# A change to a kernel

A Trainium2 kernel in raw Bass. Each change is traced through the code before it is run; then its result is given, and at the end why.

## The inputs

From the reference program:

~~~python
D_MODEL = 1024
BATCH = 1
SEQ = 256
DEPTH = 1
CHUNK = 64
D_MIX = D_MODEL
N_GROUPS = 4
GROUP_W = D_MIX // N_GROUPS
HEAD_DIM = 64
FOX_HEADS = GROUP_W // HEAD_DIM
FOX_DH = HEAD_DIM
Q_BLOCK = 128
FOX_BIAS_INIT = 2.0
GDN_HEADS = GROUP_W // HEAD_DIM
GDN_DK = HEAD_DIM
GDN_DV = HEAD_DIM
GDN_CONV = 4
HG_HEADS = GROUP_W // HEAD_DIM
HG_DK = HEAD_DIM
HG_DV = HEAD_DIM
HG_KW = HG_HEADS * HG_DK
GLA_HEADS = GROUP_W // HEAD_DIM
GLA_DV = HEAD_DIM
GLA_DK = HEAD_DIM // 2
GLA_KW = GLA_HEADS * GLA_DK
GLA_RANK = 16
GLA_NORM = 16.0
LA_BLOCK = 16
D_FF = ((8 * D_MODEL // 3 + 255) // 256) * 256
FFN_CONV = 3
EPS = 1e-6
IN_SIZES = (
    3 * GROUP_W, FOX_HEADS,
    3 * GROUP_W, GDN_HEADS, GDN_HEADS, GROUP_W,
    HG_KW, HG_KW, GROUP_W, GROUP_W,
    2 * GLA_KW, GROUP_W, GLA_RANK, GROUP_W,
)
IN_COLS = sum(IN_SIZES)
A_HEADS = 8
A_HEAD_DIM = 64
A_WIDTH = A_HEADS * A_HEAD_DIM
MOBA_BLOCK = 256
MOBA_TOPK = 3
MOBA_Q_CHUNK = 32
B_HEADS = 8
B_NOPE = 64
B_ROPE = 32
def setup_inputs(seed=0):
    out = dict(first_inputs(seed))
    for name, value in second_inputs(seed + 1).items():
        if name != "x":
            out[name + "_2"] = value
    return out
def setup_inputs(seed=0):
    import zlib
    import numpy as np
    out = dict(_drawn_inputs(seed))
    spreads = {}
    factors = {'fox_b_f': 19.006,
     'gla_b_gk': 4.737,
     'ffn_conv_b': 4.253,
     'mix_norm_g_2': 8.0,
     'q_norm_g_2': 8.0,
     'kv_norm_g_2': 8.0,
     'ffn_norm_g_2': 43.766,
     'final_norm_g_2': 7.497}
    for name, (base, spread) in spreads.items():
        noise = np.random.default_rng([zlib.crc32(name.encode()), seed]).standard_normal(out[name].shape)
        drawn = base * np.exp(spread * noise) if base else spread * noise
        out[name] = jnp.asarray(drawn.astype(out[name].dtype))
    for name, factor in factors.items():
        out[name] = (out[name] * factor).astype(out[name].dtype)
    return out
~~~

## The kernel

This version passes the check below. Parts that the changes do not touch are left out, as marked.

~~~python
import itertools
import math
import numpy as np
import concourse.bass as bass
from concourse import mybir
F32 = mybir.dt.float32
F16 = mybir.dt.float16
I32 = mybir.dt.int32
U32 = mybir.dt.uint32
ALU = mybir.AluOpType
ACT = mybir.ActivationFunctionType
AX = mybir.AxisListType
# ... lines 13 to 20 left out
ROUND = 12582912.0
SLOT = 2048
NSLOTS = 5
NG = 32
# ... lines 25 to 37 stand in the diff
ROWS_OUT = [max(0, min(NG, n - 90)) for n in range(128)]
ROW_GELU = 90
OPENINGS = {4: 0, 5: 0, 6: 0, 8: 1, 9: 1, 10: 1, 13: 2, 14: 2, 15: 2, 16: 2}
W_UP = 64.0
# ... lines 42 to 44 left out
X_UP = 16.0
# ... lines 46 to 136 left out
class Banks:
# ... lines 138 to 143 left out
    def take(self, pe, *use, hold=False, counted=True, evictions=1):
        b = self.order.pop(0)
        if not hold:
            self.order.append(b)
        if self.uses[b]:
            pe.wait_ge(self.emptied[b], self.uses[b])
        self.uses[b] += evictions
        self.fills[b] += counted
        self.of[use] = (b, self.uses[b], self.fills[b])
        return self.tiles[b]
# ... lines 154 to 157 left out
    def fill(self, *use):
        return self.filled[self.of[use][0]]
    def empty(self, *use):
        return self.emptied[self.of[use][0]]
    def full(self, *use):
        b, _, n = self.of[use]
        return self.filled[b], n
    def free(self, *use):
        b, n, _ = self.of[use]
        return self.emptied[b], n
    def left(self, *use):
        b, n, _ = self.of[use]
# ... lines 170 to 172 left out
        self.t, self.at, self.end = tensor, at, end
    def take(self, *shape):
        n = int(np.prod(shape))
        assert self.at + n <= self.end, (self.at, n, self.end)
        ap = self.t[:, self.at:self.at + n]
        self.at += n
        if len(shape) == 2:
            return ap.rearrange("p (a b) -> p a b", a=shape[0])
        if len(shape) == 3:
            return ap.rearrange("p (a b c) -> p a b c", a=shape[0], b=shape[1])
        return ap
class Memory:
    pass
def memory(nc):
# ... lines 187 to 193 left out
    m.HT = sbuf("HT", 2 * D)[:, :].rearrange("p (c n) -> p c n", c=8)
# ... lines 195 to 201 left out
    def halves(at):
        return t[:, at:at + 1024].bitcast(F16)
# ... lines 204 to 240 left out
        for _ in range(2):
# ... lines 242 to 263 left out
    first = Arena(t, a.at, END)
# ... lines 265 to 267 left out
    lent = Arena(m.ring, 2 * SLOT, 5 * SLOT)
# ... lines 269 to 274 left out
        at = lent.at
        m.Kl[n] = []
        for _ in range(2):
# ... lines 278 to 291 left out
    m.ang, m.kk, m.posf = a.take(2, 48), a.take(2, 48), a.take(2)
# ... lines 293 to 324 left out
    ht = m.HT.rearrange("p c n -> p (c n)")
# ... lines 326 to 330 left out
    def f16(ap, *shape):
        ap = ap.bitcast(F16)
        if len(shape) == 2:
            return ap.rearrange("p (a b) -> p a b", a=shape[0])
        if len(shape) == 3:
            return ap.rearrange("p (a b c) -> p a b c", a=shape[0], b=shape[1])
        if len(shape) == 4:
            return ap.rearrange("p (a b c d) -> p a b c d", a=shape[0], b=shape[1], c=shape[2])
        return ap
    spare = m.ring[:, 4 * SLOT:5 * SLOT]
    lent = m.ring[:, 3 * SLOT:4 * SLOT]
    m.answers = t[:, 0:128 * NT].rearrange("p (j n) -> p j n", n=NT)
    at0, _ = CONST_AT["causal"]
    a = Arena(m.cst, at0, NCONST)
    m.xh, m.xl = (f16(a.take(1024), 8, 256) for _ in range(2))
    late = [a.take(512), small[:, 0:512]]
    m.late = [x_.rearrange("p (j n) -> p j n", j=2) for x_ in late]
    m.Wh, m.Wl = ([f16(x_[:, 256 * k:256 * (k + 1)], 2, 256) for k in range(2)]
                  for x_ in (t[:, 32768:33280], small[:, 512:1024]))
    m.slots16 = f16(small[:, 512:1024], 4, 256)
# ... lines 351 to 357 stand in the diff
    g = Arena(t, 128 * NT, 32768)
    m.h_rows = g.take(1024)
    m.row_sums = m.h_rows
    m.fetched = [g.take(1024) for _ in range(3)]
    g = Arena(t, 33792, END)
    m.row_at = g.take(NG).bitcast(U32)
    m.row_gate, m.row_dots, m.row_sel = (g.take(NG) for _ in range(3))
    a = Arena(t, 16384, 128 * NT)
# ... lines 366 to 392 left out
    a, _ = COL_AT[name]
# ... lines 394 to 398 left out
    at = FIRST_AT[name]
# ... lines 400 to 418 left out
class Loads:
    def __init__(self, d, ring, s):
        self.ring, self.s = ring, s
        self.src, self.at = [], {}
# ... lines 423 to 451 left out
        self.before = [max((j for j in range(i) if self.k[j] == k), default=None) for i, k in enumerate(self.k)]
    def slot(self, i):
        k = self.k[i]
        n = math.prod(self.src[i].shape[1:])
        return self.ring[:, k * SLOT:k * SLOT + n]
# ... lines 457 to 461 left out
    def landed(self, i):
        return self.s[f"slot{self.k[i]}_landed"], 16 * self.nth[i]
# ... lines 464 to 476 left out
    for _ in by_turns(*gens):
# ... lines 478 to 482 left out
    for i, _ in enumerate(first):
# ... lines 484 to 489 left out
    for n, _ in enumerate(gdn):
        for _ in range(2 if n < 18 else 1):
            next(side, None)
    for _ in side:
# ... lines 494 to 498 left out
        for _ in range({"behind": 1, "front": 0, "between": 1 + last}[place]):
            for attention in steps:
                next(attention, None)
        for _ in range(n):
            next(filler)
        for _ in range({"behind": 0, "front": 2, "between": 1 - last}[place]):
# ... lines 505 to 507 left out
    for _ in range(3):
        next(conv)
    for _ in range(4):
        next(first)
    run(conv)
UN = 1.0 / (W_UP * X_UP)
UN_Y = 1.0 / (W_UP * ACT_UP)
SPLIT_OF = {"w_up": 0, "w_down": 22, "w_in2": 33, "w_a": 49, "w_b": 51, "w_out2": 53, "w_query": 57}
def tensor_program(k):
    pe, s, m, ps, ld = k.nc.tensor, k.s, k.m, k.ps, k.ld
    ident, ones = K(m, "ident"), K(m, "ones")
    HT = m.HT
# ... lines 520 to 522 left out
    def norm_tile(n, t):
        for q in range(2):
# ... lines 525 to 529 left out
            tr.then_inc(ps.fill("norm", n, t, q), 1)
# ... lines 531 to 544 left out
    def project_split(name, hT, widths, first, order, chunks=8):
        for g, t in order:
# ... lines 547 to 549 left out
            for c in range(chunks):
                j = first + chunks // 4 * g + c // 4
                if t == 0 and c % 4 == 0:
                    pe.wait_ge(s["split_lo"], j + 1)
                mov = [x_.rearrange("p (c n) -> p c n", n=w)[:, c % 4, :] for x_ in k.split_buffer(j, 4 * w)]
                mm = three(b[:, 0:w], [x_[:, c, ts_] for x_ in hT], mov, c == 0, c == chunks - 1)
            mm.then_inc(ps.fill(name, g, t), 1)
            yield
    def project_pieces(name, hT, widths, first, chunks=8, buffer=k.split_buffer, split=s["split_lo"]):
# ... lines 559 to 690 left out
        for n, (src, at) in enumerate(((m.kn, 1), (m.kb, 1), (m.qn, 2), (m.qi, 2))):
# ... lines 692 to 882 left out
    def fox():
# ... lines 884 to 892 left out
        for i0 in range(2):
# ... lines 894 to 900 left out
            mm.then_inc(ps.fill("fox_c", i0), 1)
# ... lines 902 to 910 left out
    first = project_pieces("proj", (m.h0h, m.h0l), FIRST_GROUPS, 2, 8, k.first_buffer, s["first_lo"])
# ... lines 912 to 919 left out
    def out_half(half, t, g):
# ... lines 921 to 924 left out
        if t == 0:
            pe.wait_ge(*ld.landed(i))
# ... lines 927 to 929 left out
        if half:
            mm.then_inc(ps.fill("out", g, t), 1)
# ... lines 932 to 956 left out
    for q in range(11):
        pe.wait_ge(s["split_lo"], SPLIT_OF["w_down"] + q + 1)
# ... lines 959 to 979 left out
        for n, _ in enumerate(heads_done):
# ... lines 981 to 984 left out
    def latent():
# ... lines 986 to 993 left out
        for t in range(2):
            for i in range(2):
# ... lines 996 to 999 left out
                mm.then_inc(ps.fill("lat_q", t, i), 1)
        yield
        for t in range(2):
            for i in range(2):
                b = ps.take(pe, "lat_kv", t, i)
                pe.matmul(b[:, :], m.cT[:, 2, t * 128:(t + 1) * 128], m.wkv[:, 512 * i:512 * i + 512],
                          start=True, stop=True).then_inc(ps.fill("lat_kv", t, i), 1)
# ... lines 1007 to 1025 left out
        for n, _ in enumerate(pieces):
# ... lines 1027 to 1039 left out
    pe.wait_ge(s["h_split"], 6)
    for _ in range(2):
# ... lines 1042 to 1044 left out
    pe.wait_ge(s["h_split"], 8)
    for _ in range(4):
# ... lines 1047 to 1049 left out
    fill = filler()
# ... lines 1051 to 1057 left out
    for _ in range(3):
# ... lines 1059 to 1068 left out
    next(out2)
# ... lines 1070 to 1073 left out
    sk = ld.slot(ld.at["sub"]).rearrange("p (b n) -> p b n", b=16)
    for t in range(2):
        for q4 in range(4):
            b = ps.take(pe, "sub", t, q4)
            if (t, q4) == (0, 0):
                pe.wait_ge(*ld.landed(ld.at["sub"]))
                for i in range(8):
                    pe.wait_ge(*ps.free("query", i))
            for i in range(4):
                kk = 4 * q4 + i
# ... lines 1084 to 1103 stand in the diff
                           (m.xh[:, c, NG:256], m.xl[:, c, NG:256]), c == 0, c == 7, between if 8 * j + c >= 4 else None)
        mm.then_inc(ps.fill("u", q), 1)
        for _ in between:
            pass
    def slots(t):
# ... lines 1109 to 1112 left out
        pe.transpose(b[:, 256:384], m.slot_gate[t].rearrange("p h k -> p (h k)"),
                     ident).then_inc(ps.fill("slots", t), 1)
    def gates(g):
        oh1, oh2 = m.oh1[g % 2], m.oh2[g % 2]
        for hf in range(2):
# ... lines 1118 to 1120 left out
            for i in range(4):
                for part in range(2):
                    mm = pe.matmul(b[:, i * 128:(i + 1) * 128], oh1[:, 2 * hf + i // 2, :, i % 2],
                                   oh2[:, part, 2 * hf + i // 2, :, i % 2],
                                   start=(part == 0), stop=(part == 1))
                    if (i, part) == (3, 1):
# ... lines 1127 to 1141 stand in the diff
                for odd in range(2):
                    c = 2 * i + odd
                    mm = three(acc[i][:, odd * 256:odd * 256 + NT], (w_h[:, j, c, :], w_l[:, j, c, :]),
                               (m.Wh[q % 2][:, j, 0:NT], m.Wl[q % 2][:, j, 0:NT]), (q, j, odd) == (0, 0, 0),
# ... lines 1146 to 1152 stand in the diff
        for t in range(2):
            rows = min(128, NT - 128 * t)
            for c in (2 * i, 2 * i + 1):
                tr = pe.transpose(ps.tile("fin", t, i // 2)[0:rows, (c % 4) * 128:(c % 4 + 1) * 128],
                                  m.acc_kept[:, c, 128 * t:128 * t + rows], ident)
            if i % 2:
                tr.then_inc(ps.fill("fin", t, i // 2), 1)
    for q in range(62):
        expert_out_ready(q)
        expert_out(q, range(4)).then_inc(s["v_done"], 1)
    for i in range(4):
# ... lines 1164 to 1166 left out
        mm.then_inc(s["v_done"], 1)
        if i == 0:
# ... lines 1169 to 1172 left out
            pe.wait_ge(s["rows_used"], 2 * NG)
# ... lines 1174 to 1179 left out
def vector_program(k):
    nv, s, m, ps, ld = k.nc.vector, k.s, k.m, k.ps, k.ld
# ... lines 1182 to 1192 left out
    def variance(name, ap, scale):
        nv.tensor_scalar(ap, ap, scale, EPS, ALU.mult, ALU.add).then_inc(s["variance"], 1)
        variances[0] += 1
        k.power[name] = variances[0]
    def evict(use, dst, src, scale=None):
# ... lines 1198 to 1200 left out
        else:
            nv.tensor_scalar(dst, src, scale, None, ALU.mult).then_inc(ps.empty(*use), 1)
# ... lines 1203 to 1221 left out
    def h_lo(n, t):
        hi, lo = ((m.hh, m.hl), (m.hh2, m.hl2), (m.xh, m.xl))[n - 1]
        for q in range(2):
            at = (slice(None), slice(4 * q, 4 * q + 4), slice(t * 128, (t + 1) * 128))
            nv.wait_ge(s["h_high"], 4 * (n - 1) + 2 * t + q + 1)
            nv.scalar_tensor_tensor(out=lo[at], in0=m.HT[at], scalar=X_UP, in1=hi[at],
                                    op0=ALU.mult, op1=ALU.subtract).then_inc(s["h_split"], 1)
    def split_lo(j):
# ... lines 1230 to 1233 left out
        nv.scalar_tensor_tensor(out=lo, in0=ld.slot(i), scalar=W_UP, in1=hi,
                                op0=ALU.mult, op1=ALU.subtract).then_inc(s["split_lo"], 1)
# ... lines 1236 to 1241 left out
    def out_norm(p, gain, at, gated, parts=2):
# ... lines 1243 to 1264 left out
        nv.scalar_tensor_tensor(out=dst, in0=x, scalar=-1.0, in1=x, op0=ALU.mult,
                                op1=ALU.min).then_inc(s["soft_in"], 1)
    def log_sigmoid(n, dst, x):
        nv.wait_ge(s["soft_ln"], n)
        return nv.scalar_tensor_tensor(out=dst, in0=x, scalar=0.0, in1=dst, op0=ALU.min, op1=ALU.subtract)
    def attention(p, n_heads, scale, base, lag=1, parts=1):
# ... lines 1271 to 1323 left out
    def first_lo(i):
# ... lines 1325 to 1327 left out
        nv.scalar_tensor_tensor(out=lo, in0=ld.slot(j), scalar=W_UP, in1=hi,
                                op0=ALU.mult, op1=ALU.subtract).then_inc(s["first_lo"], 1)
    def first_h_lo(t):
        for q in range(2):
            at = (slice(None), slice(4 * q, 4 * q + 4), slice(t * 128, (t + 1) * 128))
            nv.wait_ge(s["first_h_high"], 2 * t + q + 1)
            nv.scalar_tensor_tensor(out=m.h0l[at], in0=m.HT[at], scalar=X_UP, in1=m.h0h[at],
                                    op0=ALU.mult, op1=ALU.subtract).then_inc(s["first_h_split"], 1)
    taps = C(m, "gconv", 8, 16)
    nv.tensor_scalar(taps, taps, UN, None, ALU.mult).then_inc(s["conv_taps"], 1)
# ... lines 1338 to 1395 left out
        nv.scalar_tensor_tensor(out=g, in0=sp, scalar=-1.0, in1=m.ea.unsqueeze(1).broadcast_to([128, 2, 4]),
                                op0=ALU.mult, op1=ALU.mult).then_inc(s["gdn_g"], 1)
# ... lines 1398 to 1588 left out
        at = FIRST_AT["fox_q"]
# ... lines 1590 to 1616 left out
    first = projection()
# ... lines 1618 to 1620 left out
    def whole_T(name, dst, at=0, chunks=8):
# ... lines 1622 to 1625 left out
    def add_to_x(name, g, t):
        x_ = m.X[:, t, g * 512:(g + 1) * 512]
        nv.wait_ge(*ps.full(name, g, t))
        nv.scalar_tensor_tensor(out=x_, in0=ps.tile(name, g, t)[:, :], scalar=1.0 if name == "out" else UN_Y, in1=x_,
                                op0=ALU.mult, op1=ALU.add).then_inc(ps.empty(name, g, t), 1)
# ... lines 1631 to 1653 left out
        ang, kk, posf = m.ang, m.kk, m.posf
# ... lines 1655 to 1680 left out
    def act_lo(i):
        nv.wait_ge(s["act_hi"], i + 1)
        nv.scalar_tensor_tensor(out=m.al[:, i, :], in0=m.us[i % 4][:, 0, :], scalar=ACT_UP, in1=m.ah[:, i, :],
                                op0=ALU.mult, op1=ALU.subtract).then_inc(s["act_lo"], 1)
# ... lines 1685 to 1688 left out
        for kk in range(2):
# ... lines 1690 to 1708 left out
    def add_tile(t):
        nv.wait_ge(*((s["down_first"], 1) if t == 0 else (s["down"], 11)))
        for hf in range(2):
            x_ = m.X[:, t, hf * 512:(hf + 1) * 512]
# ... lines 1713 to 1731 left out
    def lo_T(use, hi, lo, c0, t):
        at = (slice(None), slice(c0, c0 + 4), slice(t * 128, (t + 1) * 128))
        nv.wait_ge(*ps.left(*use))
        nv.scalar_tensor_tensor(out=lo[at], in0=four(ps.tile(*use)[:, :]), scalar=ACT_UP, in1=hi[at], op0=ALU.mult,
                                op1=ALU.subtract).then_inc(ps.empty(*use), 1)
# ... lines 1737 to 1804 left out
        nv.scalar_tensor_tensor(out=ap, in0=ps.tile(name, g, t)[:, :], scalar=UN_Y, in1=ap, op0=ALU.mult,
                                op1=ALU.mult).then_inc(ps.empty(name, g, t), 1)
# ... lines 1807 to 1855 left out
    fill = filler()
    second_mixers(attention("moba", 8, 0.125, 4, 2, 2), latent(), fill, "between")
    for t in range(2):
        lo_T(("mla", "y_T", t), m.yh, m.yl, 4, t)
    split_lo(52)
# ... lines 1861 to 1863 left out
    split_lo(53)
    gated("branch_b", 0, 0)
    gated("branch_b", 1, 0)
    split_lo(54)
    for c0 in (0, 4):
        lo_T(("merged_T", 0, c0), m.gh, m.gl, c0, 0)
    gated("branch_b", 0, 1)
    gated("branch_b", 1, 1)
    split_lo(55)
# ... lines 1873 to 1878 stand in the diff
            evict(("query", i), m.qq[:, 2 * i:2 * i + 2, :],
# ... lines 1880 to 1885 stand in the diff
        second = []
        for i in range(2):
            after(first[i])
            second.append(step(nv.match_replace(spare[i], val[i][:, 0:8], values[i], -3.0e38)))
        for i in range(2):
            nv.max_index(ix[i][:, 0:8].bitcast(U32), val[i][:, 0:8], values[i])
        for i in range(2):
            after(second[i])
            second[i] = step(nv.max(val[i][:, 8:16], spare[i]))
        for i in range(2):
            after(second[i])
            ins = nv.max_index(ix[i][:, 8:16].bitcast(U32), val[i][:, 8:16], spare[i])
        return ins
    def choose(t):
        sl, top, idx, best, pos = m.sl[t], m.top[t], m.idx[t], m.best[t], m.pos[t]
        cand = m.cand[:, :, 0:NCAND]
        for h in range(8):
            if h % 2 == 0:
                nv.wait_ge(*ps.free("sub", t, h // 2))
# ... lines 1905 to 1910 left out
        for h in range(0, 8, 2):
# ... lines 1912 to 1914 left out
            if h == 6:
                ins.then_inc(s["chosen"], 1)
            yield
    def name_slots(t):
        gate, best, pos = m.slot_gate[t], m.best[t], m.pos[t]
        nv.wait_ge(s["chosen"], t + 1)
        nv.tensor_tensor(gate, best, best[:, :, 0:1].broadcast_to([128, 8, 16]),
                         ALU.subtract).then_inc(s["gate_in"], 1)
# ... lines 1923 to 1941 left out
        if t == 0:
            for i in range(2):
                for q4 in range(4):
                    nv.wait_ge(*ps.free("sub", i, q4))
# ... lines 1946 to 1974 left out
    def slots_evicted(t):
# ... lines 1976 to 1980 left out
        after(c)
        nv.scalar_tensor_tensor(out=m.slots16[:, 3, sl_], in0=b[:, 256:384], scalar=G_UP, in1=m.slots16[:, 2, sl_],
                                op0=ALU.mult, op1=ALU.subtract).then_inc(ps.empty("slots", t), 1)
# ... lines 1984 to 1994 stand in the diff
        numbers = m.iota2.unsqueeze(1).broadcast_to(shape)
        of = [m.slots16[:, i, t0:t0 + 8].rearrange("p (b n) -> p b n", b=4).unsqueeze(2).broadcast_to(shape)
              for i in range(4)]
# ... lines 1998 to 2015 left out
    def weigh_late(q):
        n = k.gated(q)
        w = m.answers[:, 2 * q:2 * q + 2, 0:n]
        if n < NT:
            nv.wait_ge(s["late"], q - LATE + 1)
# ... lines 2021 to 2025 left out
    def w_lo(n):
        nv.wait_ge(s["w_hi"], n + 1)
        nv.tensor_tensor(m.Wl[n % 2][:, :, 0:NT], m.answers[:, 2 * n:2 * n + 2, :], m.Wh[n % 2][:, :, 0:NT],
                         ALU.subtract).then_inc(s["w_lo"], 1)
    def row_in(r):
        kk = r % 3
# ... lines 2032 to 2034 left out
        nv.tensor_tensor_reduce(out=m.fetched[kk], in0=m.fetched[kk], in1=m.h_rows, scale=1.0, scalar=0.0, op0=ALU.mult,
                                op1=ALU.add, accum_out=m.row_dots[:, r:r + 1]).then_inc(s["rows_used"], 1)
# ... lines 2037 to 2039 left out
    def row_out(r):
        n = NG + r
        kk = n % 3
        nv.wait_ge(s[f"fetched{kk}_landed"], 16 * (n // 3 + 1))
        if r == 0:
            nv.wait_ge(s["row_weights"], 1)
            nv.wait_ge(s["rows_used"], NG)
# ... lines 2047 to 2061 left out
    c = step(nv.tensor_scalar(rows, K(m, "iota")[:, 0:16], 2.0, 14.0 * WIDE, ALU.mult, ALU.add))
    after(c)
    nv.scalar_tensor_tensor(out=m.starts, in0=K(m, "iota")[:, 0:16].unsqueeze(2).broadcast_to([128, 16, 2]),
                            scalar=16.0, in1=rows.unsqueeze(2).broadcast_to([128, 16, 2]), op0=ALU.mult,
# ... lines 2066 to 2084 stand in the diff
            w_lo(0)
            w_lo(1)
        if q > LATE:
            weigh_late(q - 1)
        rows_turn(q)
    weigh_late(63)
    nv.tensor_reduce(m.row_sel, ident.rearrange("p (k f) -> p f k", k=NK), AX.X, ALU.add).then_inc(s["row_sel_one"], 1)
    nv.wait_ge(s["row_sel_one"], 1)
# ... lines 2093 to 2099 stand in the diff
    def acc_out(i):
        nv.wait_ge(s["v_done"], 63 + i)
        nv.tensor_copy(m.acc_kept[:, 2 * i:2 * i + 2, :],
                       two(ps.tile("acc", i)[:, :])[:, :, 0:NT]).then_inc(ps.empty("acc", i), 1)
    def x_final(t, hf):
        hs_ = slice(hf * 512, (hf + 1) * 512)
        nv.wait_ge(*ps.full("fin", t, hf))
        nv.scalar_tensor_tensor(out=m.X_back[:, t, hs_], in0=ps.tile("fin", t, hf)[:, :], scalar=1.0 / W_UP,
# ... lines 2108 to 2137 left out
def scalar_program(k):
    na, s, m, ps, ld = k.nc.scalar, k.s, k.m, k.ps, k.ld
# ... lines 2140 to 2149 left out
    def evict(use, dst, src, scale=None):
# ... lines 2151 to 2153 left out
        else:
            na.activation(dst, src, ACT.Copy, scale=scale).then_inc(ps.empty(*use), 1)
# ... lines 2156 to 2162 left out
    def norm_scaled(n, t):
        na.wait_ge(s["rstd"], k.power["norm", n, t])
        na.activation(m.xs[n][:, t, 0:512], m.X[:, t, 0:512], ACT.Copy,
                      scale=m.ss[n][:, 2 * t:2 * t + 1]).then_inc(s["norm_half_a"], 1)
    def norm_turned(n, t):
        b = ps.tile("norm", n, t, 0)
        na.wait_ge(*ps.full("norm", n, t, 0))
        for i in range(4):
            ins = na.activation(m.HT[:, i, t * 128:(t + 1) * 128], b[:, i * 128:(i + 1) * 128], ACT.Copy,
                                scale=C(m, ("norm1", "norm2", "mix", "ffn")[n], i))
        ins.then_inc(ps.empty("norm", n, t, 0), 1)
    def h_hi(n, t):
        hi = (m.hh, m.hh2, m.xh)[n - 1]
        for q in range(2):
            at = (slice(None), slice(4 * q, 4 * q + 4), slice(t * 128, (t + 1) * 128))
            na.wait_ge(*ps.free("norm", n, t, q))
            na.activation(hi[at], m.HT[at], ACT.Copy, scale=X_UP).then_inc(s["h_high"], 1)
    def split_hi(j, freed=None):
        i = k.split_load(j)
        hi, _ = k.split_buffer(j, ld.src[i].shape[1])
        na.wait_ge(*ld.landed(i))
        if freed:
            na.wait_ge(*freed)
        na.activation(hi, ld.slot(i), ACT.Copy, scale=W_UP).then_inc(s["split_hi"], 1)
# ... lines 2187 to 2190 left out
        na.activation(ap, ap, ACT.Ln, bias=1.0).then_inc(s["soft_ln"], 1)
# ... lines 2192 to 2227 left out
    def first_hi(i):
        j = k.first_load(i)
        hi, _ = k.first_buffer(i, ld.src[j].shape[1])
        na.wait_ge(*ld.landed(j))
# ... lines 2232 to 2235 left out
        na.activation(hi, ld.slot(j), ACT.Copy, scale=W_UP).then_inc(s["first_hi"], 1)
    def first_h_hi(t):
        for q in range(2):
            at = (slice(None), slice(4 * q, 4 * q + 4), slice(t * 128, (t + 1) * 128))
            na.wait_ge(*ps.free("norm", 0, t, q))
            na.activation(m.h0h[at], m.HT[at], ACT.Copy, scale=X_UP).then_inc(s["first_h_high"], 1)
# ... lines 2242 to 2247 left out
    def gdn_conv():
        for piece in range(3):
            na.wait_ge(*ps.full("conv", piece))
            for kk in range(2):
                i = 2 * piece + kk
                ins = na.activation(m.conv[:, i, :], ps.tile("conv", piece)[:, kk * 256:(kk + 1) * 256], ACT.Copy,
                                    scale=C(m, "gconv", 4 * i + 3))
# ... lines 2255 to 2315 left out
    def masked_keys(p):
        for i in range(2):
            na.wait_ge(*ps.free(p, "T", i))
        na.activation(m.kTm[p][:, 0, :], m.kT[p][:, 0, :], ACT.Copy,
                      scale=K(m, "hm32")[:, 0:1]).then_inc(s[p + "_km_act"], 1)
    def decayed(p, nb):
        def level_inputs(lev):
# ... lines 2323 to 2325 left out
            na.activation(m.E[p][lev % 2], ps.tile(p, "span", lev)[:, 0:nb * 256].rearrange("p (i n) -> p i n", i=nb),
                          ACT.Exp, scale=1.0 / LA_UP).then_inc(ps.empty(p, "span", lev), 1)
# ... lines 2328 to 2362 left out
        for n, _ in enumerate(decayed("hg", 2)):
# ... lines 2364 to 2388 left out
    first = projection()
# ... lines 2390 to 2412 left out
    def act_hi(i):
        na.wait_ge(s["ffn_product"], i + 1)
        na.activation(m.ah[:, i, :], m.us[i % 4][:, 0, :], ACT.Copy, scale=ACT_UP).then_inc(s["act_hi"], 1)
    for i in range(22):
# ... lines 2417 to 2420 left out
        for kk in range(2):
            blk = i + 22 * kk
            ins = na.activation(u_[:, kk, :], b[:, kk * 256:(kk + 1) * 256], ACT.Identity,
                                scale=C(m, "fconv", 3 * blk + 2), bias=C(m, "fbias", blk))
# ... lines 2425 to 2477 left out
    def hi_T(use, hi, c0, t):
        at = (slice(None), slice(c0, c0 + 4), slice(t * 128, (t + 1) * 128))
        na.wait_ge(*ps.full(*use))
        na.activation(hi[at], four(ps.tile(*use)[:, :]), ACT.Copy, scale=ACT_UP).then_inc(ps.empty(*use), 1)
# ... lines 2482 to 2515 left out
    split_hi(41, (s["h_split"], 8))
# ... lines 2517 to 2519 left out
    fill = filler()
    second_mixers(attention("moba", 8, 4, 2, 2), latent(), fill, "front")
# ... lines 2522 to 2526 left out
    for c0 in (0, 4):
        hi_T(("merged_T", 0, c0), m.gh, c0, 0)
    for j in (55, 56):
# ... lines 2530 to 2535 stand in the diff
            evict(("query", i), m.qq[:, 2 * i:2 * i + 2, :],
# ... lines 2537 to 2563 stand in the diff
                na.wait_ge(s["late_weighed"], q - LATE - 1)
            ins = na.activation(m.late[q % 2][:, :, 0:n], src[:, :, 0:n], ACT.Gelu, scale=scale)
            ins.then_inc(s["late"] if n < NT else ps.empty("u", q), 1)
        if n < NT:
            ins = na.activation(m.answers[:, 2 * q:2 * q + 2, n:NT], src[:, :, n:NT], ACT.Gelu, scale=scale)
            ins.then_inc(ps.empty("u", q), 1)
    def keep_gates(g):
# ... lines 2571 to 2573 left out
        for hf in range(2):
            na.wait_ge(*ps.full("G", g, hf))
            na.activation(m.answers[:, n:128, 8 * g + 4 * hf:8 * g + 4 * hf + 4],
                          ps.tile("G", g, hf)[:, :].rearrange("p (t j) -> p j t", t=4)[:, n:128, :],
                          ACT.Copy, scale=1.0 / G_UP).then_inc(ps.empty("G", g, hf), 1)
    def w_hi(n):
        if n >= 2:
            na.wait_ge(s["v_done"], n - 1)
        na.copy(m.Wh[n % 2][:, :, 0:NT], m.answers[:, 2 * n:2 * n + 2, :]).then_inc(s["w_hi"], 1)
    for q in range(64):
        if q == 63:
            for hf in range(2):
                na.wait_ge(*ps.free("G", GROUPS - 1, hf))
            w_hi(0)
            w_hi(1)
        gelu(q)
        for t in range(2):
# ... lines 2591 to 2597 stand in the diff
    for q in range(64):
# ... lines 2599 to 2605 stand in the diff
    def acc_out(i):
        na.wait_ge(s["v_done"], 63 + i)
        na.copy(m.acc_kept[:, 2 * i:2 * i + 2, :],
                two(ps.tile("acc", i)[:, :])[:, :, 0:NT]).then_inc(ps.empty("acc", i), 1)
# ... lines 2610 to 2621 left out
    for t in range(2):
        na.wait_ge(s["last_gain"], t + 3)
        na.wait_ge(s["rstd"], k.power["final", t])
        na.activation(m.res[:, t, 512:1024], m.res[:, t, 512:1024], ACT.Copy,
                      scale=m.fin[:, 2 * t:2 * t + 1]).then_inc(s["last_result"], 1)
        na.wait_ge(s["last_result"], t + 1)
        if t == 0:
            na.dma_start(k.out[0, NG:NG + 128, 512:1024], m.res[:, 0, 512:1024]).then_inc(s["out_stored"], 16)
        else:
            na.dma_start(k.out[0, NG + 128:256, 512:1024], m.res[0:128 - NG, 1, 512:1024]).then_inc(s["out_stored"], 16)
            na.dma_start(k.out[0, 0:NG, 512:1024], m.res[128 - NG:128, 1, 512:1024]).then_inc(s["out_stored"], 16)
def gpsimd_program(k):
    ng, s, m, ps = k.nc.gpsimd, k.s, k.m, k.ps
# ... lines 2635 to 2656 left out
        for _ in range(24):
# ... lines 2658 to 2674 left out
        for _ in range(6):
# ... lines 2676 to 2696 left out
        for _ in range(8):
# ... lines 2698 to 2726 left out
        for _ in range(3):
# ... lines 2728 to 2731 left out
        for _ in range(3):
# ... lines 2733 to 2736 left out
        for _ in range(3):
# ... lines 2738 to 2741 left out
        for _ in range(6):
# ... lines 2743 to 2745 left out
    first = projection()
    for _ in range(4):
# ... lines 2748 to 2775 left out
    def choose(t):
        tv = m.top[t].rearrange("p (h s) k -> p h s k", s=2)
        if t == 0:
            for i in range(2):
                for q4 in range(4):
                    ng.wait_ge(*ps.full("sub", i, q4))
        else:
            ng.wait_ge(s["chosen"], 1)
# ... lines 2784 to 2791 left out
    for i in range(NK):
        ng.dma_start(m.h_rows[i * NG:(i + 1) * NG, :], m.xs[3][0:NG, 0, :]).then_inc(s["rows_placed"], 16)
# ... lines 2794 to 2796 left out
    for i in range(NK):
        rows, at = slice(i * NG, (i + 1) * NG), slice(i * NG, (i + 1) * NG)
        ng.dma_start(m.row_at[rows, :], m.places[0:NG, at]).then_inc(s["rows_placed"], 16)
        ng.dma_start(m.row_gate[rows, :],
                     m.slot_gate[0].rearrange("p h k -> p (h k)")[0:NG, at]).then_inc(s["rows_placed"], 16)
# ... lines 2802 to 2805 left out
        at = slice(i * 256, (i + 1) * 256)
        ng.tensor_tensor(m.h_rows[:, at], m.h_rows[:, at], m.fetched[2][:, at], ALU.mult).then_inc(s["h_rows"], 1)
    for n in range(2 * NG):
# ... lines 2809 to 2812 left out
        ng.indirect_dma_start(
            out=m.fetched[n % 3], out_offset=None, in_=k.d["expert_rows" if n < NG else "expert_v"],
            in_offset=bass.IndirectOffsetOnAxis(ap=m.row_at[:, n % NG:n % NG + 1], axis=0),
# ... lines 2816 to 2818 left out
def sync_program(k):
    sp, s, m, ps, ld = k.nc.sync, k.s, k.m, k.ps, k.ld
# ... lines 2821 to 2823 left out
    read = [ps.full("conv", 0)]
    read += [(s["first_lo"], i + 1) for i in range(14)]
    read += [(s["out_half"], g + 1) for g in range(2)]
# ... lines 2827 to 2834 stand in the diff
            sp.dma_start(m.rows[:, :], k.d["rows"]).then_inc(s["rest_landed"], 16)
        if i == ld.at["sub"]:
            for g in range(2):
                for t in range(2):
                    sp.wait_ge(*ps.free("out2", g, t))
            for t in range(2):
                sp.dma_start(k.kept[t], m.X[:, t, :]).then_inc(s["x_kept"], 16)
        if i == ld.v[40]:
            sp.wait_ge(s["v_done"], 30)
            sp.dma_start(m.X_back[:, 0, :], kept[NG:NG + 128]).then_inc(s["x_back"], 16)
            sp.dma_start(m.X_back[0:128 - NG, 1, :], kept[NG + 128:256]).then_inc(s["x_back"], 16)
            sp.dma_start(m.X_back[128 - NG:128, 1, :], kept[0:NG]).then_inc(s["x_back"], 16)
            sp.dma_start(m.final_gain, k.d["final_g"]).then_inc(s["final_gain_landed"], 16)
        if i == ld.v[3]:
            sp.wait_ge(*ps.full("G", GROUPS - 1, 1))
        if i == ld.at["w_out"] + 2:
# ... lines 2851 to 2853 left out
        if ld.before[i] is not None:
            sp.wait_ge(*read[ld.before[i]])
        sp.dma_start(ld.landing(i), src).then_inc(s[f"slot{ld.k[i]}_landed"], 16)
    sp.wait_ge(s["result"], 1)
    sp.dma_start(k.out[0, NG:NG + 128, 0:512], m.res[:, 0, 0:512]).then_inc(s["out_stored"], 16)
    sp.wait_ge(s["result"], 2)
    sp.dma_start(k.out[0, NG + 128:256, 0:512], m.res[0:128 - NG, 1, 0:512]).then_inc(s["out_stored"], 16)
    sp.dma_start(k.out[0, 0:NG, 0:512], m.res[128 - NG:128, 1, 0:512]).then_inc(s["out_stored"], 16)
    sp.wait_ge(s["out_stored"], 96)
def program(nc, d, out):
# ... lines 2864 to 2867 left out
    k.ps = Banks(nc, k.s)
    k.ld = Loads(d, k.m.ring, k.s)
    k.power = {}
    def split_load(j):
        for name, first in SPLIT_OF.items():
            if j >= first:
                i = k.ld.at[name] + j - first
        return i
    def split_buffer(j, n):
# ... lines 2877 to 2879 left out
        return [x_[:, 0:n] for x_ in bufs[i % len(bufs)]]
    def first_load(i):
        return k.ld.at["w_in_t"] + 1 + i
    def first_buffer(i, n):
        return [x_[:, 0:n] for x_ in k.m.pairs0[PAIRS_OF[i]]]
    def first_read(i):
        j = max((j for j in range(i) if PAIRS_OF[j] == PAIRS_OF[i]), default=None)
        if j is None:
            return k.ps.full("conv", 0) if PAIRS_OF[i] == 0 else None
        if j < 2:
# ... lines 2890 to 2896 stand in the diff
        return 8 * sum(1 for b in GATES_IN if b <= q)
# ... lines 2898 to 2903 stand in the diff
    scalar_program(k)
    gpsimd_program(k)
    sync_program(k)
def lay_n(w, widths, per=4):
    chunks = w.shape[0] // 128
    v = w.reshape(chunks, 128, -1)
    flat, at = [], 0
# ... lines 2911 to 2923 left out
    at, part = 0, {}
# ... lines 2925 to 2984 left out
~~~

## The check

Each version is built for the chip and then run in the instruction-level simulator with its race detector on. The run must end, and the outputs must be finite and agree with the reference within bounds. A version can fail by a data race, a semaphore race, a deadlock, NaN or inf, wrong values, a read of memory that it has not written, or a refusal by the build. The simulator fills memory that was never written with NaN and refuses most reads of bytes that still belong to an earlier tile.

## Change 1, to the kernel above

~~~diff
--- before.py
+++ after.py
@@ -25,13 +25,14 @@
 NT = S - NG
 NK = 128 // NG
 GROUPS = NT // 8
-WHOLE = 3
-LATE = 26
-SLOTS_AFTER = (10, 24)
-EXP_AFTER = (6, 20)
+EARLY = 6
+LATE = 28
+EARLY_LO = {3: (0,), 4: (1,), 5: (2, 3, 4), 7: (5,)}
+EARLY_HI = {3: (0,), 4: (1, 2), 5: (3,), 6: (4, 5)}
+SLOTS_AFTER = (13, 26)
+EXP_AFTER = (8, 22)
 GATES_IN = {LATE + 35 * g // (GROUPS - 1): g for g in range(GROUPS)}
-SEARCH = {3: 1, 4: 1, 5: 2, 6: 1, 7: 1, 8: 2, 9: 1, 10: 2, 11: 1, 12: 1, 13: 1, 14: 1, 15: 2, 16: 2, 17: 1, 18: 1,
-          19: 2, 20: 1, 21: 1, 22: 2}
+SEARCH = {**{q: 1 for q in range(64)}, 0: 2, 1: 2, 2: 2}
 WIDE = 5
 NCAND = 16 * WIDE + 2 * (16 - WIDE)
 ROWS_IN = [max(0, min(NG, 5 * (n - 63) // 4)) for n in range(128)]
@@ -351,7 +352,8 @@
     m.iota2 = f16(m.cst[:, 128:256], 128, 2)
     x_ = m.X.rearrange("p t n -> p (t n)")
     ht = m.HT.rearrange("p c n -> p (c n)")
-    m.halves_h, m.halves_l = ([f16(b_[:, 1024 * i:1024 * (i + 1)]) for b_ in (x_, spare, ht)] for i in range(2))
+    first = [t[:, at:at + 2048] for at in (8704, 10752, 29696)] + [lent]
+    m.halves_h, m.halves_l = ([f16(b_[:, 1024 * i:1024 * (i + 1)]) for b_ in first + [ht, x_, spare]] for i in range(2))
     a = Arena(t, 32768, END)
     m.oh1 = [f16(a.take(512), 4, 128, 2) for _ in range(2)]
     m.oh2 = [f16(lent[:, 1024 * k:1024 * (k + 1)], 2, 4, 128, 2) for k in range(2)]
@@ -1084,20 +1086,12 @@
                 mm = pe.matmul(b[:, i * 128:(i + 1) * 128], m.qq[:, kk, t * 128:(t + 1) * 128], sk[:, kk, :],
                                start=True, stop=True)
             mm.then_inc(ps.fill("sub", t, q4), 1)
-    def expert_in_whole(q):
-        w = ld.slot(ld.u[q]).rearrange("p (j c n) -> p j c n", j=2, c=8)
-        b = ps.take(pe, "u", q)
-        pe.wait_ge(*ld.landed(ld.u[q]))
-        for j in range(2):
-            for c in range(8):
-                mm = pe.matmul(b[:, j * 256:j * 256 + NT], w[:, j, c, :], HT[:, c, NG:256], start=(c == 0), stop=(c == 7))
-        mm.then_inc(ps.fill("u", q), 1)
     def expert_in(q):
-        kk = (q - WHOLE) % 3
+        kk = k.halves(q)
         w_h, w_l = (x_[kk].rearrange("p (j c n) -> p j c n", j=2, c=8) for x_ in (m.halves_h, m.halves_l))
         b = ps.take(pe, "u", q)
         between = gates(GATES_IN[q]) if q in GATES_IN else iter(())
-        pe.wait_ge(s["expert_lo"], q - WHOLE + 1)
+        pe.wait_ge(s["expert_lo"], q + 1)
         for j in range(2):
             for c in range(8):
                 mm = three(b[:, j * 256:j * 256 + NT], (w_h[:, j, c, :], w_l[:, j, c, :]),
@@ -1127,15 +1121,12 @@
                         mm.then_inc(ps.fill("G", g, hf), 1)
                     yield
     for q in range(64):
-        if q < WHOLE:
-            expert_in_whole(q)
-        else:
-            expert_in(q)
+        expert_in(q)
         if q in SLOTS_AFTER:
             slots(SLOTS_AFTER.index(q))
     acc = [ps.take(pe, "acc", i, hold=True, counted=False) for i in range(4)]
     def expert_out(q, banks):
-        kk = (64 - WHOLE + q) % 3
+        kk = k.halves(64 + q)
         w_h, w_l = (x_[kk].rearrange("p (j c n) -> p j c n", j=2, c=8) for x_ in (m.halves_h, m.halves_l))
         for i in banks:
             for j in range(2):
@@ -1146,7 +1137,7 @@
                                (q, j) == (63, 1), shared=True)
         return mm
     def expert_out_ready(q):
-        pe.wait_ge(s["expert_lo"], 64 - WHOLE + q + 1)
+        pe.wait_ge(s["expert_lo"], 64 + q + 1)
         pe.wait_ge(s["w_lo"], q + 1)
     def kept_turned(i):
         pe.wait_ge(*ps.free("acc", i))
@@ -1873,6 +1864,11 @@
     split_lo(56)
     for c0 in (0, 4):
         lo_T(("merged_T", 1, c0), m.gh, m.gl, c0, 1)
+    def expert_lo(n):
+        i, kk = k.expert(n), k.halves(n)
+        nv.wait_ge(s["expert_hi"], n + 1)
+        nv.scalar_tensor_tensor(out=m.halves_l[kk], in0=ld.slot(i), scalar=W_UP, in1=m.halves_h[kk],
+                                op0=ALU.mult, op1=ALU.subtract).then_inc(s["expert_lo"], 1)
     added_and_normed("out2", 3, 57)
     for i in range(8):
         if i % 2:
@@ -1880,6 +1876,8 @@
                   ps.tile("query", i)[:, :].rearrange("p (k n) -> p k n", k=2), UN)
         if 61 + i < 65:
             split_lo(61 + i)
+        for n in EARLY_LO.get(i, ()):
+            expert_lo(n)
     phase(1)
     def top16(values, val, ix, spare):
         first = [step(nv.max(val[i][:, 0:8], values[i])) for i in range(2)]
@@ -1984,11 +1982,6 @@
         yield
     second, naming = choose(1), [name_slots(0), name_slots(1)]
     chosen = all_of(choose(0), naming[0], itertools.islice(second, 8), slots_evicted(0), second, naming[1])
-    def expert_lo(n):
-        i, kk = k.expert(n), n % 3
-        nv.wait_ge(s["expert_hi"], n + 1)
-        nv.scalar_tensor_tensor(out=m.halves_l[kk], in0=ld.slot(i), scalar=W_UP, in1=m.halves_h[kk],
-                                op0=ALU.mult, op1=ALU.subtract).then_inc(s["expert_lo"], 1)
     def one_hots(g):
         t0, oh1, oh2 = NG + 8 * g, m.oh1[g % 2], m.oh2[g % 2]
         shape = [128, 4, 128, 2]
@@ -2066,19 +2059,16 @@
                             op1=ALU.min).then_inc(s["iota"], 1)
     for _ in range(8):
         next(chosen)
-    expert_lo(0)
     nv.wait_ge(s["iota"], 2)
-    for _ in range(2):
-        next(chosen)
-    expert_lo(1)
-    for q in range(WHOLE, 64):
+    for q in range(64):
         if q == SLOTS_AFTER[1] + 1:
             next(slots_evicted(1))
         if q + 1 in GATES_IN:
             one_hots(GATES_IN[q + 1])
-        expert_lo(q + 2 - WHOLE)
+        if q + 2 >= EARLY:
+            expert_lo(q + 2)
         for _ in range(SEARCH.get(q, 0)):
-            next(chosen)
+            next(chosen, None)
         if q - 1 in GATES_IN:
             weigh(GATES_IN[q - 1])
         if q == 63:
@@ -2093,7 +2083,7 @@
     nv.tensor_scalar(m.row_sel, m.row_sel, W_UP, None, ALU.mult).then_inc(s["row_sel"], 1)
     for q in range(64):
         if q + 2 < 64:
-            expert_lo(64 - WHOLE + q + 2)
+            expert_lo(64 + q + 2)
             w_lo(q + 2)
         rows_turn(64 + q)
     ss = m.fin
@@ -2530,6 +2520,22 @@
         split_hi(j)
     for c0 in (0, 4):
         hi_T(("merged_T", 1, c0), m.gh, c0, 1)
+    def expert_hi(n):
+        i, kk = k.expert(n), k.halves(n)
+        na.wait_ge(*ld.landed(i))
+        if n == 3:
+            na.wait_ge(s["split_lo"], 65)
+        elif n == 4:
+            na.wait_ge(s["h_split"], 12)
+        elif n == 5:
+            na.wait_ge(s["x_kept"], 32)
+        elif n == 6:
+            na.wait_ge(*ps.full("sub", 1, 3))
+        elif 7 <= n < 67:
+            na.wait_ge(*ps.full("u", n - 3))
+        elif n >= 67:
+            na.wait_ge(s["v_done"], n - 66)
+        na.activation(m.halves_h[kk], ld.slot(i), ACT.Copy, scale=W_UP).then_inc(s["expert_hi"], 1)
     added_and_normed("out2", 3, 57)
     for i in range(8):
         if i % 2 == 0:
@@ -2537,27 +2543,17 @@
                   ps.tile("query", i)[:, :].rearrange("p (k n) -> p k n", k=2), UN)
         if 61 + i < 65:
             split_hi(61 + i, ps.full("query", i))
+        for n in EARLY_HI.get(i, ()):
+            expert_hi(n)
     phase(1)
     for t in range(2):
         for q4 in range(4):
             use = ("sub", t, q4)
             evict(use, m.sl[t][:, 4 * q4:4 * q4 + 4, :], four(ps.tile(*use)[:, :]))
-    def expert_hi(n):
-        i, kk = k.expert(n), n % 3
-        na.wait_ge(*ld.landed(i))
-        if n == 0:
-            na.wait_ge(s["x_kept"], 32)
-        elif n == 2:
-            na.wait_ge(*ps.full("u", WHOLE - 1))
-        elif 3 <= n < 67 - WHOLE:
-            na.wait_ge(*ps.full("u", n - 3 + WHOLE))
-        elif n >= 67 - WHOLE:
-            na.wait_ge(s["v_done"], n - 66 + WHOLE)
-        na.activation(m.halves_h[kk], ld.slot(i), ACT.Copy, scale=W_UP).then_inc(s["expert_hi"], 1)
     def gelu(q):
         n = k.gated(q)
         src = ps.tile("u", q)[:, :].rearrange("p (j n) -> p j n", j=2)
-        scale = 1.0 if q < WHOLE else UN
+        scale = UN
         na.wait_ge(*ps.full("u", q))
         if n:
             if q - LATE >= 2:
@@ -2591,7 +2587,10 @@
             if q == EXP_AFTER[t]:
                 na.wait_ge(s["gate_in"], t + 1)
                 na.activation(m.slot_gate[t], m.slot_gate[t], ACT.Exp).then_inc(s["gate_exp"], 1)
-        expert_hi(q + 3 - WHOLE)
+        if q == 0:
+            expert_hi(EARLY)
+        if q + 3 > EARLY:
+            expert_hi(q + 3)
         if q in GATES_IN:
             keep_gates(GATES_IN[q])
     na.wait_ge(s["late_weighed"], 64 - LATE)
@@ -2599,7 +2598,7 @@
         if q + 2 < 64:
             w_hi(q + 2)
         if q + 3 < 64:
-            expert_hi(64 - WHOLE + q + 3)
+            expert_hi(64 + q + 3)
         if 64 + q == ROW_GELU:
             na.wait_ge(s["rows_used"], NG)
             na.activation(m.row_dots, m.row_dots, ACT.Gelu).then_inc(s["row_gelu"], 1)
@@ -2827,8 +2826,7 @@
     read += [ps.full("out", g, 1) for g in range(2)]
     read += [(s["split_lo"], j + 1) for j in range(65)]
     read += [ps.full("sub", 1, 3)]
-    read += [ps.full("u", q) if q < WHOLE else (s["expert_lo"], q - WHOLE + 1) for q in range(64)]
-    read += [(s["expert_lo"], 64 - WHOLE + q + 1) for q in range(64)]
+    read += [(s["expert_lo"], n + 1) for n in range(128)]
     for i, src in enumerate(ld.src):
         if i == ld.at["w_in_n"]:
             sp.dma_start(m.cst[:, 576:NCONST], k.d["consts"][:, 576:NCONST]).then_inc(s["rest_landed"], 16)
@@ -2890,7 +2888,9 @@
             return k.ps.full("conv", j + 1)
         return (k.s["proj_half"], (j - 2) // 2 + 1) if j % 2 == 0 else k.ps.full("proj", (j - 2) // 2, 1)
     def expert(n):
-        return k.ld.u[n + WHOLE] if n < 64 - WHOLE else k.ld.v[n - 64 + WHOLE]
+        return k.ld.u[n] if n < 64 else k.ld.v[n - 64]
+    def halves(n):
+        return n if n < 4 else 4 + (n - 4) % 3
     def answered(g):
         return next(q for q in GATES_IN if GATES_IN[q] == g)
     def gated(q):
@@ -2898,6 +2898,7 @@
     k.kept = nc.dram_tensor("x_kept", (2, 128, D), F32, kind="Internal").ap()
     k.split_load, k.split_buffer = split_load, split_buffer
     k.first_load, k.first_buffer, k.first_read = first_load, first_buffer, first_read
+    k.halves = halves
     k.expert, k.answered, k.gated = expert, answered, gated
     tensor_program(k)
     vector_program(k)
~~~

### Trace

1. Hunks, in order.
- Constants: WHOLE goes. EARLY=6, LATE 26→28, SLOTS_AFTER (13,26), EXP_AFTER (8,22); EARLY_LO and EARLY_HI are new and SEARCH is replaced.
- Memory: halves become seven buffers: t[8704:10752], t[10752:12800], t[29696:31744], ring slot 3 (`lent`), `ht`, `x_`, `spare` (ring slot 4).
- Tensor: `expert_in_whole` goes; `expert_in` and `expert_out` index by `k.halves` and wait on unshifted `expert_lo`.
- Vector: `expert_lo` moves up and runs early through EARLY_LO; the main loop starts at q=0 and uses `next(chosen, None)`.
- Scalar: `expert_hi` moves up with new waits; the gelu scale is always UN.
- Sync: `read` for all 128 expert loads is `expert_lo`.
- Program: `expert` loses its offset; `halves` is new and is set on k before the engine programs.

2. Indices. `halves(n)` gives 0,1,2,3 for n=0..3, then 4,5,6,4,... for n=4,5,6,7. So n=4 is ht, 5 is x_, 6 is spare, 7 is ht again. `first + [ht, x_, spare]` has 4+3=7 entries, and the comprehension uses `first` before anything shadows it. Each buffer has 2048 fp32 columns, and f16 of 1024 columns gives 2048 halves, which is one slot. Shapes fit.

3. Counts of `expert_hi`. The early pass issues 0 (i=3), 1,2 (i=4), 3 (i=5), 4,5 (i=6). Then q=0 issues 6, and `q + 3 > EARLY` starts at q=4 with 7, ending at q=63 with 66. The last loop issues 67 (q=0) up to 127 (q=60). This is 0..127 in order, each once.

4. Counts of `expert_lo`. Early: 0,1,2,3,4,5. The loop has q=4→6 and q=63→65, then 64+q+2 gives 66 up to 127 at q=61. All appear in order, so `expert_lo` ≥ n+1 means n is done. `expert_in(q)` waits q+1 and `expert_out` waits 64+q+1. They match.

5. Does the early interleaving deadlock? Vector at i=5 issues lo(2), lo(3), lo(4); lo(4) needs hi(4), which Scalar issues at i=6 after evicting query 6. That needs PE to finish query 6. The pieces are w_query 57..64, one per query, and `split_hi(61 + i, ps.full("query", i))` says query i uses piece 57+i, so query 6 uses 63, split by Vector at i=2. Vector at i=5 is past that. hi(3) waits `split_lo` 65, given by split_lo(64) at i=3. hi(5) waits `x_kept` 32; its stores wait for out2 to be evicted. lo(5) at i=7 follows hi(5) at i=6.

6. Do the loads arrive for those? If the expert loads rotate over three slots, u5 needs lo(2), issued at i=5 before the block on lo(4), and u4 needs lo(1) from i=4. The rotation itself is in left-out lines of Loads. `elif n == 6` waiting on `ps.full("sub", 1, 3)` before writing `spare` indicates that sub sits in slot 4 and does not stand before u0..u5. The printed lines show no cycle.

7. Reuse waits. n=7 writes ht, last read by u4, and waits full("u",4). n=66 waits full("u",63). n=67 reuses the buffer of n=64, which is v0, and waits `v_done` 1. All are n-3, which matches three rotating buffers from index 4 on. `v_done` counts one per `expert_out` up to q=61.

8. ht overwritten by hi(4): readers of HT are `h_hi` (Scalar) and `h_lo` (Vector). `h_split` reaches 12 with the last `h_lo(3,...)`, which itself waited for `h_high`. The PE reader `expert_in_whole` is removed, and the new path reads xh and xl. The wait `h_split` 12 closes this.

9. x_ overwritten by hi(5), now earlier than the sub evictions. Its known readers are the norm, already covered by the h_split wait in front, and the stores, closed by `na.wait_ge(s["x_kept"], 32)`.

10. Slot 3 against `oh2`. n=3 is read by `expert_in(3)`. `one_hots(0)` is issued at Vector q=27, since the first key of GATES_IN is 28. Vector at q=27 has passed lo(29), whose hi waited full("u",26). Hence u3 is complete. The return of slot 3 to loads is gated by `ld.v[3]` waiting on the last G.

11. t[8704:12800] against `answers`. One row is NT=224 wide; 8704/224=38.9 and 12800/224=57.1. Rows 38,39 are written by gelu(19), which waits full("u",19), beyond u0 and u1. `keep_gates` begins at q=28. Closed for later writers. Earlier tenants lie in left-out allocations. Scalar has waited full("query",3), which follows the h split, so earlier users on Vector, Scalar and PE have finished unless a tenant outlives the query phase; the lines printed show none there.

12. t[29696:31744] is `fetched[0]` and `fetched[1]` (28672+1024 onward). Could a gather overwrite halves 2 before u2 is read? The gathers come after the `row_gate` DMAs from `slot_gate[0]`. The exponential on those gates follows gelu(8), which waits full("u",8). The DMA waits are not shown, but the gate values cannot be final before u8, so u2 is done. The product before them uses only `fetched[2]`, outside the range.

13. The search schedule. Steps of `chosen`: 8 before the loop, then 2,2,2,1,1,... By q=5 there are 17, by q=10 22, by q=26 38. The old table consumed 8+2+27=37 without a default, so at least 37 exist; if they number about 37, all are finished before q=27, where `next(slots_evicted(1))` and one_hots(0) come. PE after u26 needs names(1): Vector at q=27 can pass lo(29), so it is not blocked earlier.

14. First slots: PE runs slots(0) after u13. With two equal choose and name passes and one eviction step in 37, choose plus naming take about 18, and the eviction is about step 9+18=27, which falls at q=15. There Vector has already issued lo(13), so PE can reach slots(0).

15. EXP_AFTER 8: `gate_exp` needs u8, so lo(8), issued at Vector q=6, step 18. If `name_slots(0)` waits for `gate_exp` in an earlier step than 18, Vector would stop before lo(8) and all would hang. The waiting line is in left-out text. The estimate puts naming's end near step 18, and the normalising would be among its last actions. This stays open and thin. For the second, u22 needs lo(22) at q=20, which is step 32; naming[1] ends near 37, which gives the same or more room.

16. LATE=28: GATES_IN spans 28..63 with 28 distinct keys (35·g//27). The `late_weighed` total 64−LATE and `gated` follow the constant. Gelu scale UN is 1/(W_UP·X_UP), and all u are now split products, so values agree.

17. Operands: Activation Copy SBUF to f16 SBUF and scalar_tensor_tensor with SBUF operands are the forms already used in `split_hi` and `split_lo`. VectorE inputs all start at partition 0, so the quadrant hazard in the Trainium skill (VectorE: DVE Perf Modes) does not arise.

18. Weighing. No printed line shows a fault. The riskiest new access is the early write of `x_` and `ht`, closed by `x_kept` 32 and `h_split` 12. What remains is the unseen place of the `gate_exp` wait (a hang) and unseen tenants of t[8704:12800]. The forecast is a pass, with a hang the likeliest failure.

Verdict before the run: it passes the check (chance of passing: 70 in 100).

### Result

The version deadlocked.

~~~text
DeadlockException: Deadlock detected!
simulate(): machine quiescent with 42 timeline(s) still parked — deadlock:
  core 0 I-14357: parked on SemWait { wait: SyncWait { sync_type: semaphore, id: 224, ant_name: Some("w_hi"), wait_mode: sem_ge_imm, wait_value: Some(1), wait_reg: None }, receive_overhead_ns: 7 }
  core 0 I-16194: parked on SemWait { wait: SyncWait { sync_type: semaphore, id: 114, ant_name: Some("bank6_emptied"), wait_mode: sem_ge_imm, wait_value: Some(69), wait_reg: None }, receive_overhead_ns: 4 }
  core 0 I-16822: parked on SemWait { wait: SyncWait { sync_type: semaphore, id: 179, ant_name: Some("rows_used"), wait_mode: sem_ge_imm, wait_value: Some(1), wait_reg: None }, receive_overhead_ns: 8 }
  core 0 I-17387: parked on SemWait { wait: SyncWait { sync_type: semaphore, id: 173, ant_name: Some("expert_lo"), wait_mode: sem_ge_imm, wait_value: Some(67), wait_reg: None }, receive_overhead_ns: 0 }
  core 0 I-8548: parked on SemWait { wait: SyncWait { sync_type: semaphore, id: 176, ant_name: Some("w_lo"), wait_mode: sem_ge_imm, wait_value: Some(1), wait_reg: None }, receive_overhead_ns: 29 }
[cut]
~~~

## Trying a fix

The cut message shows Vector in `w_lo(0)` on w_hi 1, PE on w_lo 1 and a wait for bank6_emptied 69, likely Scalar's `na.wait_ge(*ps.free("G", GROUPS - 1, hf))` before `w_hi(0)`. The rows_used 1 and expert_lo 67 waits are likely Pool and Sync behind them. NT = 224 gives 28 groups. With LATE = 28, group 27's key is 28 + 35 = 63, formerly 61. At q=63 Scalar waits for group 27's banks before its own `keep_gates(27)`, later in that pass. `weigh(GATES_IN[q - 1])` would need q=64, so group 27 is never weighed either. `LATE = 28` set this off. The last key must be at most 62. A span of 33 keeps LATE and restores 61; moving the wait alone would leave `weigh(27)` missing.

~~~diff
--- before.py
+++ after.py
@@ -32,5 +32,5 @@
 SLOTS_AFTER = (13, 26)
 EXP_AFTER = (8, 22)
-GATES_IN = {LATE + 35 * g // (GROUPS - 1): g for g in range(GROUPS)}
+GATES_IN = {LATE + 33 * g // (GROUPS - 1): g for g in range(GROUPS)}
 SEARCH = {**{q: 1 for q in range(64)}, 0: 2, 1: 2, 2: 2}
 WIDE = 5
~~~

Since 33 exceeds 27, the 28 keys stay distinct, from 28 to 61. Scalar keeps group 27 at q=61 and Vector weighs it at q=62, both before the wait at q=63. Three more steps between keys could be no issue: three banks per pass out of eight reach back only to passes whose evictions are issued. Left-out tenants of the rotated halves, now in another order at the end, could still hide a second fault. A pass is likelier than not. Chance of passing: 72 in 100.

The patched version passed the check.

The run confirms that ending at 61 removes the deadlock; the patched version was not run on a chip. The patch cures both halves, the wait and the missing `weigh(27)`. It gives up only the wider spread: 28 groups enter over 34 passes. "Three more steps between keys" is wrong: against the span of 35 there are two fewer gaps of two, which leaves 21 gaps of one and 6 of two. The second-fault worry was a guess at left-out lines.

## Why change 1 failed

The rule comes from the code: an engine that waits on an increment that it issues itself later in its own program never proceeds. In Scalar's q=63 trip the wait on the last group's banks stands in front of `keep_gates(GATES_IN[q])`, whose `then_inc(ps.empty("G", g, hf), 1)` it needs. Before the change the last key, 26 + 35 = 61, kept these lines in order. A chip would hang too (not run).

The trace in hindsight. Step 16 went wrong. It worked out "GATES_IN spans 28..63" and closed on distinct keys and `late_weighed`, assuming that the last key was harmless. Putting 63 into the printed uses would have shown the fault. Step 3 also ran Scalar's loop to "ending at q=63 with 66" without the `if q == 63:` block in front. Its count of the code is right, but Scalar stops in that block and `expert_hi(66)` is never reached.

Step 10 misorders one trip: at q=27 `one_hots(0)` stands before `expert_lo(29)`, so only lo(28) has passed, and its hi waited for u25. Step 13 names lo(29) in the same way, although `next(slots_evicted(1))` opens that trip. Both conclusions still hold.

The possible hang at `gate_exp` in step 15 sits on lines that the patched version keeps, and it did not occur there. Forecasting a pass with a hang as the likeliest failure aimed at the wrong wait. Step 18's "No printed line shows a fault" is false, because the lines that hang are all printed.

To carry over. When a constant that shifts a schedule table changes, put the table's last key into every loop that uses it at q, q+1 or q-1, and check that each use still falls inside the loop and before the wait that needs it.
